# A change to a kernel

A Trainium2 kernel in raw Bass. Each change is traced through the code before it is run; then its result is given, and at the end why.

## The inputs

From the reference program:

~~~python
D_MODEL = 1024
BATCH = 1
SEQ = 256
DEPTH = 2
N_A_LAYERS = DEPTH // 2
N_B_LAYERS = DEPTH - N_A_LAYERS
N_DENSE = (DEPTH + 1) // 2
N_MOE = DEPTH // 2
HGRN_HEADS = 8
HGRN_HEAD_DIM = D_MODEL // HGRN_HEADS
HGRN_CHUNK = 64
NSA_HEADS = 16
NSA_KV_HEADS = 4
NSA_HPG = NSA_HEADS // NSA_KV_HEADS
NSA_HEAD_DIM = D_MODEL // NSA_HEADS
N_BRANCH = 3
CMP_BLOCK = 32
CMP_STRIDE = 16
CMP_HIDDEN = 256
SLC_BLOCK = 64
SLC_TOP = 16
WINDOW = 512
Q_BLOCK = 128
REL_BUCKETS = 32
REL_MAX_DIST = 2048
FFN_DIM = 2816
N_EXPERTS = 8
TOP_K = 2
EXPERT_DIM = 3584
NORM_EPS = 1e-6
NEG_INF = -1e30
FORCE_BONUS = 1e4
kernel_name = "hybrid_hgrn2_nsa_yoco_moe"
_drawn_inputs = setup_inputs
def setup_inputs(seed: int = 0) -> dict:
    key = jax.random.key(seed)
    ks = jax.random.split(key, 32)
    f32 = jnp.float32
    H, dh, G = NSA_HEADS, NSA_HEAD_DIM, NSA_KV_HEADS
    def nrm(k, shape, fan_in):
        return jax.random.normal(k, shape, f32) * fan_in ** -0.5
    def gain(k, shape):
        return 1.0 + 0.02 * jax.random.normal(k, shape, f32)
    return {
        'x': jax.random.normal(ks[0], (BATCH, SEQ, D_MODEL), f32),
        'norm_mix_g': gain(ks[1], (DEPTH, D_MODEL)),
        'norm_ffn_g': gain(ks[2], (DEPTH, D_MODEL)),
        'a_w_in': nrm(ks[3], (N_A_LAYERS, D_MODEL, 4 * D_MODEL), D_MODEL),
        'a_w_out': nrm(ks[4], (N_A_LAYERS, D_MODEL, D_MODEL), D_MODEL),
        'a_onorm_g': gain(ks[5], (N_A_LAYERS, HGRN_HEAD_DIM)),
        'lb_param': 0.1 * jax.random.normal(ks[6], (DEPTH, D_MODEL), f32),
        'kv_norm_g': gain(ks[7], (D_MODEL,)),
        'w_kv': nrm(ks[8], (D_MODEL, N_BRANCH * 2 * G * dh), D_MODEL),
        'k_norm_g': gain(ks[9], (N_BRANCH, dh)),
        'cmp_pos_k': 0.02 * jax.random.normal(ks[10], (CMP_BLOCK, dh), f32),
        'cmp_w1_k': nrm(ks[11], (CMP_BLOCK * dh, CMP_HIDDEN), CMP_BLOCK * dh),
        'cmp_w2_k': nrm(ks[12], (CMP_HIDDEN, dh), CMP_HIDDEN),
        'cmp_pos_v': 0.02 * jax.random.normal(ks[13], (CMP_BLOCK, dh), f32),
        'cmp_w1_v': nrm(ks[14], (CMP_BLOCK * dh, CMP_HIDDEN), CMP_BLOCK * dh),
        'cmp_w2_v': nrm(ks[15], (CMP_HIDDEN, dh), CMP_HIDDEN),
        'b_w_in': nrm(ks[16], (N_B_LAYERS, D_MODEL, H * dh + N_BRANCH * H), D_MODEL),
        'b_w_out': nrm(ks[17], (N_B_LAYERS, H * dh, D_MODEL), H * dh),
        'b_qnorm_g': gain(ks[18], (N_B_LAYERS, dh)),
        'rel_bias': 0.2 * jax.random.normal(ks[19], (REL_BUCKETS, H), f32),
        'ffn_w_gu': nrm(ks[20], (N_DENSE, D_MODEL, 2 * FFN_DIM), D_MODEL),
        'ffn_w_down': nrm(ks[21], (N_DENSE, FFN_DIM, D_MODEL), FFN_DIM),
        'moe_router': nrm(ks[22], (N_MOE, D_MODEL, N_EXPERTS), D_MODEL),
        'moe_w_gu': nrm(ks[23], (N_MOE, N_EXPERTS, D_MODEL, 2 * EXPERT_DIM), D_MODEL),
        'moe_w_down': nrm(ks[24], (N_MOE, N_EXPERTS, EXPERT_DIM, D_MODEL), EXPERT_DIM),
    }
def setup_inputs(seed=0):
    import zlib
    import numpy as np
    out = dict(_drawn_inputs(seed))
    spreads = {}
    factors = {'kv_norm_g': 5.87,
     'k_norm_g': 4.062,
     'cmp_pos_k': 22.76,
     'cmp_pos_v': 35.645,
     'b_qnorm_g': 3.703}
    for name, (base, spread) in spreads.items():
        noise = np.random.default_rng([zlib.crc32(name.encode()), seed]).standard_normal(out[name].shape)
        drawn = base * np.exp(spread * noise) if base else spread * noise
        out[name] = __import__('jax').numpy.asarray(drawn.astype(out[name].dtype))
    for name, factor in factors.items():
        out[name] = (out[name] * factor).astype(out[name].dtype)
    return out
~~~

## The kernel

This version passes the check below. Parts that the changes do not touch are left out, as marked.

~~~python
import math
from contextlib import ExitStack
import numpy as np
import concourse.bass as bass
from concourse import mybir
F32 = mybir.dt.float32
F32R = mybir.dt.float32r
I32 = mybir.dt.int32
U32 = mybir.dt.uint32
ALU = mybir.AluOpType
ACT = mybir.ActivationFunctionType
AX = mybir.AxisListType
P = 128
D = 1024
KC = D // P
T = 256
TT = T // P
BANKS = 8
RING, SLOT = 6, 2048
PAIRS = 3
# ... lines 21 to 52 left out
ITEM = tile_chunks("gate", 0) + tile_chunks("up", 0) + tile_chunks("gate", 1) + tile_chunks("dn", 0, range(KC // 2))
ITEM += tile_chunks("up", 1) + tile_chunks("dn", 0, range(KC // 2, KC)) + tile_chunks("dn", 1)
# ... lines 55 to 103 left out
def job_table():
    used, jobs, turn = [0] * BANKS, {}, [0]
    def job(name, bank=None, among=range(BANKS)):
        if bank is None:
            bank = among[turn[0] % len(among)]
            turn[0] += 1
        jobs[name] = (bank, used[bank])
        used[bank] += 1
# ... lines 112 to 131 left out
    for tt in range(TT):
        for a in range(2):
            job(("O", tt, a), (3, 2, 4, 5)[2 * tt + a])
    for b in range(2, 4):
        job(("g", b), b - 2)
    for b in range(4):
        job(("mixA", b), (0, 2, 3, 4)[b])
    for j in range(FFN // 256):
        job(("ga", j), 2 * (j % 2))
        job(("up", j), 2 * (j % 2) + 1)
    job(("biasw",), 0)
    job(("sum", 1), 7)
    for b in range(4):
        job(("down", b), 4 + b)
    turn[0] = 0
    job(("sum", 2))
    for b in range(2):
        job(("kv0", b))
# ... lines 150 to 185 left out
    for j in range(TILES):
        for a in range(GROUPS):
            inner(("gate", j, a), a)
            inner(("up", j, a), GROUPS + a)
# ... lines 190 to 193 left out
def stream_table():
    names = [(n, b) for n in ("f", "i", "q", "g", "mixA") for b in range(4)]
    for j in range(FFN // 256 + 1):
        if j < FFN // 256:
            names += [("ga", j), ("up", j)]
# ... lines 199 to 205 left out
    for n, name in enumerate(names):
# ... lines 207 to 213 left out
def trunk(nc, ins, out):
    J, JBASE, JTURN, JPER = job_table()
    HALVES, RAW, RAW_BASE, PAIR, PAIR_BASE = stream_table()
    CPOS, CWIDTH = layout(constants())
    ctx = ExitStack()
    with ctx:
        def sb(name, shape, dt=F32):
            return ctx.enter_context(nc.sbuf_tensor(name, shape, dt))
        def sem(name):
            return ctx.enter_context(nc.semaphore(name))
        ring = sb("ring", [P, RING, SLOT])
        with nc.sbuf_tensor("more", [P, 2 * PAIRS, SLOT], F32) as more:
            pass
        w_hi = sb("w_hi", [P, PAIRS, SLOT], F32R)
# ... lines 228 to 235 stand in the diff
        hT = sb("hT", [P, KC, T])
        xn = sb("xn", [P, KC, T])
        const = sb("const", [P, CWIDTH])
        cols = sb("cols", [P, ROWS])
        rstd = sb("rstd", [P, T])
        eps = sb("eps", [P, 1])
        w_router = sb("w_router", [P, KC, E])
        w_gate = sb("w_gate", [P, KC, 3 * HB])
        x_gain = sb("x_gain", [P, KC])
        w2 = sb("w2", [P, 2, 2, 2, DH])
        tb = sb("tb", [BUCKETS + 1, HB])
# ... lines 247 to 251 left out
        arena = sb("arena", [P, AR])
        ps = ctx.enter_context(nc.psum_tensor("ps", [P, BANKS, 512], F32))
# ... lines 254 to 259 left out
        def area(at, *shape, parts=P):
            n = int(np.prod(shape))
            assert at + n <= AR, (at, n)
            v = arena[0:parts, at:at + n]
            if len(shape) == 1:
                return v
            letters = "abcd"[:len(shape)]
            return v.rearrange(f"p ({' '.join(letters)}) -> p {' '.join(letters)}",
                               **{x: s for x, s in zip(letters[1:], shape[1:])})
# ... lines 269 to 287 left out
        STATE_AT.update({(1, 1): 10752, (2, 1): 3072, (3, 1): 3584, (4, 1): 11264, (5, 1): 11776, (6, 1): 14936, (7, 1): 6144})
        def state(g, a):
            if STATE_AT[g, a] is None:
                return xn[:, 2 * g - 2:2 * g, :].rearrange("p a t -> p (a t)").rearrange("p (h e) -> p h e", e=P)
            return area(STATE_AT[g, a], 4, P)
# ... lines 293 to 298 stand in the diff
        QT = area(0, KC, T)
        KT = area(2048, 2, G, T)
        raw0 = area(4096, 4, T)
        key_scaled = area(0, 2, 2, T)
        tok_scale, tok_minus = area(15108, TT), area(15110, TT)
# ... lines 304 to 359 left out
        bank_full = [sem(f"bank_full{b}") for b in range(BANKS)]
        bank_free = [sem(f"bank_free{b}") for b in range(BANKS)]
        slot_ready = [sem(f"slot_ready{s}") for s in range(RING)]
        x_loaded, const_loaded = [sem(f"x_loaded{tt}") for tt in range(TT)], sem("const_loaded")
        gains_loaded, ident_loaded, x_rstd_ready, x_unit_ready = sem("gains_loaded"), sem("ident_loaded"), sem("x_rstd_ready"), sem("x_unit_ready")
        unit_turned = sem("unit_turned")
        rows_loaded, small_loaded = sem("rows_loaded"), sem("small_loaded")
        onehot_loaded, ones_row = sem("onehot_loaded"), sem("ones_row")
        eps_set = sem("eps_set")
# ... lines 369 to 374 stand in the diff
        silu_done, hidden_made, gate_folded, pool_added = [sem(n) for n in ("silu_done", "hidden_made", "gate_folded", "pool_added")]
        act_step, dve_step, pool_step = sem("act_step"), sem("dve_step"), sem("pool_step")
        lb_diff, lb_ready, fgate_ready = sem("lb_diff"), sem("lb_ready"), sem("fgate_ready")
        logf_ready, k_ready, cum_ready = sem("logf_ready"), sem("k_ready"), sem("cum_ready")
        mid_ready, end_ready = sem("mid_ready"), sem("end_ready")
# ... lines 380 to 399 left out
        def free_bank(eng, job):
            b, k = J[job]
            if k:
                eng.wait_ge(bank_free[b], k)
            return b
        def filled(eng, job):
            b, k = J[job]
            eng.wait_ge(bank_full[b], k + 1)
            return b
# ... lines 409 to 423 left out
        SPLIT = [n for n in HALVES if n in PAIR]
        PAIR_USER = {m: [n for n in SPLIT if PAIR[n][0] == m] for m in range(PAIRS)}
        def make_hi(eng, name):
            src = raw_arrived(eng, name)
            m, k = PAIR[name]
            if k:
                halves_used(eng, PAIR_USER[m][k - 1])
            eng.activation(w_hi[:, m, :], src, ACT.Copy).then_inc(hi_ready[m], 1)
        def make_lo(eng, name):
            m, k = PAIR[name]
            eng.wait_ge(hi_ready[m], k + 1)
            eng.tensor_tensor(w_lo[:, m, :], ring[:, RAW[name][0], :], w_hi[:, m, :].bitcast(F32), ALU.subtract).then_inc(lo_ready[m], 1)
        def columns(part):
            return slice(part * 2048 // PARTS, (part + 1) * 2048 // PARTS)
        def hi_part(eng, name, part):
            src = raw_arrived(eng, name)
            m, k = PAIR[name]
            halves_used(eng, PAIR_USER[m][k - 1])
            last = eng.activation(w_hi[:, m, columns(part)], src[:, columns(part)], ACT.Copy)
            if part == PARTS - 1:
                last.then_inc(hi_ready[m], 1)
        def lo_part(eng, name, part):
            m, k = PAIR[name]
            eng.wait_ge(hi_ready[m], k + 1)
            last = eng.tensor_tensor(w_lo[:, m, columns(part)], ring[:, RAW[name][0], columns(part)], w_hi[:, m, columns(part)].bitcast(F32),
                                     ALU.subtract)
            if part == PARTS - 1:
                last.then_inc(lo_ready[m], 1)
# ... lines 452 to 460 left out
        def pair_ready(eng, name):
            m, k = PAIR[name]
            eng.wait_ge(lo_ready[m], k + 1)
# ... lines 464 to 481 left out
        def item_chunk_used(eng, m, i):
            if m in FILLS:
                b, n = bank_count(FILLS[m], i)
                eng.wait_ge(bank_full[b], n + 1)
# ... lines 486 to 499 left out
        block = ctx.enter_context(nc.Block())
        @block.sync
        def _(sp):
# ... lines 503 to 510 left out
            def slot_read(old):
                if old in PAIR:
                    sp.wait_ge(lo_ready[PAIR[old][0]], PAIR[old][1] + 1)
# ... lines 514 to 582 left out
            def after_dense(m, i):
# ... lines 584 to 588 left out
                elif m < RING + ONCE:
                    sp.wait_ge(x_lo_ready, 24)
# ... lines 591 to 611 left out
        def _(pool):
# ... lines 613 to 616 left out
            for b in range(4):
# ... lines 618 to 620 left out
                pool.tensor_scalar(v, v, -1.0, 1.0, ALU.mult, ALU.add).then_inc(k_ready, 1)
# ... lines 622 to 628 left out
            def add_squares(s):
                pool.wait_ge(squared, 4 * s)
                pool.tensor_tensor(xn[:, 0:4, :], xn[:, 0:4, :], xn[:, 4:8, :], ALU.add).then_inc(pool_added, 1)
                pool.wait_ge(pool_added, s)
                pool.tensor_tensor(xn[:, 0:2, :], xn[:, 0:2, :], xn[:, 2:4, :], ALU.add).then_inc(squares_added, 1)
# ... lines 634 to 749 left out
            def keep_rows(i):
# ... lines 751 to 758 left out
                pool.tensor_tensor(spare, spare, spare, ALU.add).then_inc(rows_free, 1)
# ... lines 760 to 771 left out
        def heads_out(act, n):
            k = filled(act, ("OT", n))
            tt, j = units[8 * n][0], n % 2
            act.activation(OT[:, 4 * j:4 * j + 4, P * tt:P * tt + P], ps[:, k, :].rearrange("p (c t) -> p c t", c=4),
                           ACT.Copy).then_inc(bank_free[k], 1)
        @block.scalar
        def _(act):
# ... lines 779 to 787 left out
            def scaled_hi(sources, gain):
                filled(act, (sources, 3))
                for b in range(4):
# ... lines 791 to 793 left out
                    last.then_inc(x_hi_ready, 1)
# ... lines 795 to 797 left out
            def token_factors(s):
# ... lines 799 to 805 left out
                act.activation(rstd[:, :], rstd[:, :], ACT.Exp, scale=-0.5).then_inc(rstd_ready, 1)
            def x_hi_of(v):
                act.activation(x_hi[:, v[0]], v[1], ACT.Copy).then_inc(x_hi_ready, 1)
# ... lines 809 to 815 left out
            for c in range(KC):
                act.wait_ge(unit_turned, c // 2 + 1)
                last = act.activation(x_hi[:, T * c:T * c + T], ps[:, 4 + c // 2, T * (c % 2):T * (c % 2) + T], ACT.Copy,
                                      scale=cols[:, ROW_MIX + c:ROW_MIX + c + 1])
                if c % 2 == 1:
                    last.then_inc(x_hi_ready, 1)
# ... lines 822 to 834 left out
            for b in range(4):
                k = filled(act, ("i", b))
                act.activation(VA[:, :, 256 * b:256 * b + 256], ps[:, k, :].rearrange("p (a n) -> p a n", a=TT), ACT.Copy).then_inc(bank_free[k], 1)
# ... lines 838 to 851 left out
            def keys_out(a):
                act.wait_ge(ke_ready, 2 * a + 2)
                for tt in range(TT):
                    k = filled(act, ("KH", tt, a))
                    act.activation(KH[:, a, tt, :, :], ps[:, k, :].rearrange("p (h d) -> p h d", h=4), ACT.Copy).then_inc(bank_free[k], 1)
            def first_state(a):
                k = filled(act, ("U", 0, a, 0))
                act.activation(state(1, a), ps[:, k, :].rearrange("p (h e) -> p h e", e=P), ACT.Copy).then_inc(bank_free[k], 1)
# ... lines 860 to 863 left out
            def heads_hi(b):
                act.wait_ge(o_turned, b + 1)
                act.activation(o_hi[:, 512 * b:512 * b + 512], ps[:, 6 + b % 2, :], ACT.Copy,
                               scale=cols[:, ROW_O:ROW_O + 1]).then_inc(x_hi_ready, 1)
# ... lines 868 to 893 left out
            refill(make_hi, act, ("g", 3))
            act.preload_act_table_set("natural_log_exp_and_others")
            for b in range(3):
                refill_after(make_hi, act, ("mixA", b))
            scaled_hi("mixA", ROW_FFN)
# ... lines 899 to 909 stand in the diff
                act.activation(SG[:, j % 2, :], gate_scaled[:, j % 2, :], ACT.Silu).then_inc(silu_done, 1)
                act.wait_ge(hidden_made, j + 1)
                if j >= 2:
                    halves_used(act, ("dn", j - 2))
                act.activation(hid[:, j % 2, 0, :], HF[:, j % 2, :], ACT.Copy).then_inc(hid_hi, 1)
                refill(make_hi, act, ("up", j))
# ... lines 916 to 924 left out
            for br in (1, 2):
# ... lines 926 to 929 left out
                if br == 1:
                    act.wait_ge(rstd_ready, 2)
                for tt in range(TT):
                    last = act.activation(VB[:, br - 1, tt, :], ps[:, k, 256 * tt:256 * tt + 256], ACT.Copy, scale=tok_scale[:, tt:tt + 1])
# ... lines 934 to 970 left out
            act.activation(GH[:, :, :], turned_hid[:, :, 0:G * NCMP], ACT.Copy).then_inc(gelu_done, 1)
            for m in range(2):
                blocks = turned_hid[:, m, 64:BOTH].rearrange("p (g n) -> p g n", g=G)
                last = act.activation(GHV[:, m, :].rearrange("p (g h n) -> p g h n", g=G, h=HP),
                                      blocks.unsqueeze(2).to_broadcast([P, G, HP, NCMP]), ACT.Copy)
# ... lines 976 to 979 left out
            act.activation(KCT, ps[:, k, 0:G * NCMP], ACT.Copy).then_inc(bank_free[k], 1)
            for s in range(len(units) + LAG):
# ... lines 982 to 998 left out
                if 1 <= s <= len(units) and not both_on_pool(s - 1):
# ... lines 1000 to 1002 left out
                    act.activation(v, v, ACT.Copy, scale=RW[:, u, 0:1]).then_inc(p_ready, 1)
                if s >= LAG:
                    u = s - LAG
                    if units[u][0]:
# ... lines 1007 to 1009 left out
                        act.activation(PTB[:, u % 4, :], ps[:, k, :], ACT.Copy).then_inc(bank_free[k], 1)
                    elif u % 2 == 1:
                        k = filled(act, ("PT", u - 1))
                        pv_release(act, u - 4)
                        act.activation(PTB[:, u % 4 - 1:u % 4 + 1, 0:T], ps[:, k, :].rearrange("p (u n) -> p u n", u=2), ACT.Copy).then_inc(bank_free[k], 1)
# ... lines 1015 to 1027 left out
            def tokens_copied(n):
                act.activation(acc[:, n // 2, 512 * (n % 2):512 * (n % 2) + 512], ps[:, HTOK[n], :], ACT.Copy).then_inc(bank_free[HTOK[n]], 1)
# ... lines 1030 to 1052 left out
            act.activation(x_mark, eps[:, :], ACT.Copy).then_inc(x_ready, 1)
# ... lines 1054 to 1056 left out
            with act.Fori(0, n_items) as i:
                for j in range(TILES):
                    if j:
                        act.wait_ge(hidden_turned, i * TILES + j)
                    for a in range(GROUPS):
                        b, k = bank_count(("gate", j, a), i)
                        act.wait_ge(bank_full[b], k + 1)
                        act.activation(SU[:, a, :], ps[:, b, 0:QUARTER], ACT.Silu).then_inc(bank_free[b], 1)
                for n in range(2):
                    b, k = bank_count(("y", n), i)
                    act.wait_ge(bank_full[b], k + 1)
# ... lines 1068 to 1070 left out
                    act.activation(yt[:, groups, :], ps[:, b, 0:PIECE * (2 - n)].rearrange("p (a d) -> p a d", d=PIECE), ACT.Copy).then_inc(bank_free[b], 1)
        @block.vector
        def _(dve):
# ... lines 1074 to 1091 left out
            for c in range(KC):
                dve.wait_ge(x_hi_ready, c // 2 + 1)
# ... lines 1094 to 1096 left out
                if c % 2 == 1:
                    last.then_inc(x_lo_ready, 1)
            def x_lo_of(v):
                x_pieces[0] += 1
                dve.wait_ge(x_hi_ready, x_pieces[0])
                dve.tensor_tensor(x_lo[:, v[0]], v[1], x_hi[:, v[0]].bitcast(F32), ALU.subtract).then_inc(x_lo_ready, 1)
            x_pieces = [4]
# ... lines 1104 to 1106 left out
            def scaled_lo(gain):
                for b in range(4):
                    x_pieces[0] += 1
                    dve.wait_ge(x_hi_ready, x_pieces[0])
# ... lines 1111 to 1113 left out
                    last.then_inc(x_lo_ready, 1)
            per_token = rstd[:, :].unsqueeze(1).to_broadcast([P, 2, T])
            def by_token(bank):
                return ps[:, bank, :].rearrange("p (m t) -> p m t", m=2)
# ... lines 1118 to 1125 left out
            for h in range(HEADS_A):
                evacuated(dve, ("f", h // 2))
                dve.tensor_scalar(FG[:, h, :], FG[:, h, :], lbs[:, 2, h:h + 1], lbs[:, 1, h:h + 1], ALU.mult, ALU.add).then_inc(fgate_ready, 1)
# ... lines 1129 to 1134 left out
            for b in range(4):
                dve.wait_ge(logf_ready, b + 1)
                for h in (2 * b, 2 * b + 1):
                    dve.tensor_tensor_scan(BC[:, h, :], K("restart"), QM[:, h, :], 0.0, ALU.mult, ALU.add).then_inc(cum_ready, 1)
# ... lines 1139 to 1151 left out
            def states(tt, a):
                dve.wait_ge(dec_ready, a + 1)
                for c in range(PER_TILE):
# ... lines 1155 to 1159 left out
                    for n in range(4):
                        at = (4 * a + n) * NCH + g
                        last = dve.scalar_tensor_tensor(state(g + 1, a)[:, n, :], state(g, a)[:, n, :], dec[:, at:at + 1],
                                                        ps[:, k, P * n:P * n + P], ALU.mult, ALU.add)
# ... lines 1164 to 1177 left out
            def heads_lo(b):
                x_pieces[0] += 1
                dve.wait_ge(x_hi_ready, x_pieces[0])
                dve.scalar_tensor_tensor(o_lo[:, 512 * b:512 * b + 512], ps[:, 6 + b % 2, :], cols[:, ROW_O:ROW_O + 1],
                                         o_hi[:, 512 * b:512 * b + 512].bitcast(F32), ALU.mult, ALU.subtract).then_inc(x_lo_ready, 1)
# ... lines 1183 to 1213 left out
            def residual(name):
                for b in range(4):
                    k = filled(dve, (name, b))
                    v = hT[:, 2 * b:2 * b + 2, :]
                    dve.tensor_tensor(v, v, ps[:, k, :].rearrange("p (c t) -> p c t", c=2), ALU.add).then_inc(bank_free[k], 1)
                    if (name, b) in PAIR and (name, b) != ("mixA", 3):
                        refill(make_lo, dve, (name, b))
                    if name == "mixB" and b == 2:
                        dve.wait_ge(tok_squared, 2)
                        dve.tensor_scalar(tok_part, tok_ssq[:, 0, :], 1.0 / D, EPS, ALU.mult, ALU.add).then_inc(tok_part_ready, 1)
                for b in range(4):
                    evacuated(dve, (name, b))
            residual("mixA")
            scaled_lo(ROW_FFN)
# ... lines 1228 to 1240 stand in the diff
                dve.wait_ge(silu_done, j + 1)
                dve.tensor_tensor(HF[:, j % 2, :], SG[:, j % 2, :], up_scaled[:, j % 2, :], ALU.mult).then_inc(hidden_made, 1)
                dve.wait_ge(hidden_made, j + 1)
                dve.wait_ge(hid_hi, j + 1)
                dve.tensor_tensor(hid[:, j % 2, 1, :], HF[:, j % 2, :], hid[:, j % 2, 0, :].bitcast(F32), ALU.subtract).then_inc(hid_lo, 1)
                refill(make_lo, dve, ("up", j))
# ... lines 1247 to 1253 left out
            for b in range(2):
                refill(make_lo, dve, ("kv0", b))
                dve.wait_ge(rstd_ready, 2)
                k = filled(dve, ("kv0", b))
                dve.tensor_tensor(raw0[:, 2 * b:2 * b + 2, :], by_token(k), per_token, ALU.mult).then_inc(bank_free[k], 1)
            dve.tensor_scalar(tok_minus, tok_scale, -1.0, None, ALU.mult)
            for br in (1, 2):
                k = filled(dve, ("k", br))
                dve.tensor_tensor(key_scaled[:, br - 1, :, :], by_token(k), per_token, ALU.mult).then_inc(bank_free[k], 1)
# ... lines 1263 to 1275 left out
            def query_scaled(b):
                k = filled(dve, ("qB", b))
                dve.tensor_tensor(QT[:, 2 * b:2 * b + 2, :], by_token(k), per_token, ALU.mult).then_inc(bank_free[k], 1)
            query_scaled(0)
            refill(make_lo, dve, ("qB", 0))
            for s in range(2):
                dve.wait_ge(shifted, 16 * 8)
                for g in range(G):
# ... lines 1284 to 1286 left out
                    dve.tensor_tensor(RC[:, s, :, NCMP * g:NCMP * g + NCMP], src,
                                      cols[:, at:at + CMP // 2].unsqueeze(2).to_broadcast([P, CMP // 2, NCMP]),
                                      ALU.add).then_inc(rc_ready, 1)
# ... lines 1290 to 1292 left out
            link(dve.tensor_scalar(gates, gates, 1.0, None, ALU.add))
# ... lines 1294 to 1300 left out
            def biased(s):
# ... lines 1302 to 1307 left out
                dve.tensor_tensor(lb, ps[:, k, 0:2 * w].rearrange("p (b t) -> p b t", b=2),
                                  BD[:, h:h + 1, T - w:T].to_broadcast([P, 2, w]), ALU.add).then_inc(bank_free[k], 1)
# ... lines 1310 to 1316 left out
            def cmp_scores(tt):
# ... lines 1318 to 1324 left out
                dve.tensor_tensor(pc[:, :, 0:reach], ps[:, k, 0:HB * NCMP].rearrange("p (h m) -> p h m", m=NCMP)[:, :, 0:reach],
                                  bass.AP(BD.tensor, BD.offset + ends, [BD.ap[0], [T, HB], [STRIDE, reach]]),
                                  ALU.add).then_inc(bank_free[k], 1)
# ... lines 1328 to 1389 left out
            dve.tensor_tensor(mask, oh[:, :, 0, :], oh[:, :, 1, :], ALU.add).then_inc(mask_ready, 1)
# ... lines 1391 to 1420 left out
            with dve.Fori(0, n_items) as i:
                for j in range(TILES):
                    for a in range(GROUPS):
# ... lines 1424 to 1426 left out
                        dve.wait_ge(bank_full[b], k + 1)
# ... lines 1428 to 1440 left out
            for a in range(2):
                for tt in range(TT):
# ... lines 1443 to 1445 left out
                    last = dve.scalar_tensor_tensor(acc[:, tt, :], picked_rows[tt][a], tw[:, tt, a + 1:a + 2], acc[:, tt, :], ALU.mult, ALU.add)
# ... lines 1447 to 1451 left out
        @block.tensor
        def _(pe):
            ident, ones, halves = K("ident"), K("ones"), K("halves")
            def mm(o, w, x, start, stop, **kw):
                return pe.matmul(o, w, x, start=start, stop=stop, **kw)
            pe.wait_ge(ident_loaded, 16)
            pe.wait_ge(gains_loaded, 16)
            b = free_bank(pe, ("rows", 0))
            pe.transpose(ps[:, b, 0:2 * KC], rows[0:2 * KC, :], ident[0:2 * KC, 0:2 * KC]).then_inc(bank_full[b], 1)
            for tt in range(TT):
                pe.wait_ge(x_loaded[tt], 16)
                for n in range(2):
                    b = free_bank(pe, ("xT", 2 * tt + n))
                    for c in range(4):
                        last = pe.transpose(ps[:, b, P * c:P * c + P], x_in[:, tt, P * (4 * n + c):P * (4 * n + c) + P], ident)
                    last.then_inc(bank_full[b], 1)
# ... lines 1468 to 1476 left out
            def token_product(b, tt, at, n, x, w, start, stop):
                for r in range(0, P, 32):
                    last = mm(ps[r:r + 32, b, at:at + n], x[:, P * tt + r:P * tt + r + 32], w, start, stop, skip_group_check=True)
                return last
            def norm_sum(s):
                b = free_bank(pe, ("sum", s))
                pe.wait_ge(squares_added, s)
                for c in range(2):
                    last = mm(ps[:, b, 0:T], ones, xn[:, c, :], c == 0, c == 1)
# ... lines 1486 to 1489 left out
                last.then_inc(bank_full[b], 1)
            def split_product(o, w, x, start, stop, **kw):
                mm(o, w[0], x[0], start, False, **kw)
                mm(o, w[0], x[1], False, False, **kw)
                return mm(o, w[1], x[0], False, stop, **kw)
            def parts(pair, f):
                return [f(v) for v in pair]
            def x_part(c, tokens=slice(0, T)):
                return [v[:, T * c + tokens.start:T * c + tokens.stop] for v in (x_hi, x_lo)]
            x_pieces = [0]
            def project(name, wait_x):
                x_parts = (o_hi, o_lo) if name[0] == "mixA" else (x_hi, x_lo)
                slot, k = PAIR[name]
                b = free_bank(pe, name)
                def sweep(weights, part, first, final):
                    for m in range(2):
                        for c in range(KC):
                            if wait_x and m == 0 and c % 2 == 0 and weights is w_hi:
                                pe.wait_ge(x_lo_ready if part else x_hi_ready, x_pieces[0] + c // 2 + 1)
                            last = mm(ps[:, b, T * m:T * m + T], weights[:, slot, 256 * c + P * m:256 * c + P * m + P], x_parts[part][:, T * c:T * c + T],
                                      first and m == 0 and c == 0, final and m == 1 and c == KC - 1, skip_group_check=True)
                    return last
                pe.wait_ge(hi_ready[slot], k + 1)
                sweep(w_hi, 0, True, False)
                sweep(w_hi, 1, False, False)
                pe.wait_ge(lo_ready[slot], k + 1)
# ... lines 1516 to 1521 stand in the diff
                for tt in range(TT):
                    if tt:
                        for step in between_tiles:
                            heads_turned(step)
# ... lines 1526 to 1528 left out
                last.then_inc(bank_full[b], 1)
            def dense(name):
                for b in range(4):
                    project((name, b), b == 0)
            project(("f", 0), True)
            pe.wait_ge(rows_loaded, 16 * 10)
            pe.wait_ge(const_loaded, 16)
            b = free_bank(pe, ("rows", 1))
            pe.transpose(ps[:, b, 0:ROWS], rows[0:ROWS, :], ident[0:ROWS, 0:ROWS]).then_inc(bank_full[b], 1)
            for b in range(1, 4):
                project(("f", b), False)
            for b in range(4):
                project_tokens(("i", b))
            def keys_turned(a):
                pe.wait_ge(ke_ready, 2 * a + 2)
                for tt in range(TT):
                    b = free_bank(pe, ("KH", tt, a))
                    for n in range(4):
                        last = pe.transpose(ps[:, b, P * n:P * n + P], KE[:, 4 * a + n, P * tt:P * tt + P], ident)
                    last.then_inc(bank_full[b], 1)
            def updates(tt, a):
# ... lines 1550 to 1553 left out
                banks = [free_bank(pe, ("U", tt, a, c)) for c in chunks]
                for n in range(4):
                    h = 4 * a + n
                    for c, b in zip(chunks, banks):
                        r = slice(CH * c, CH * c + CH)
                        last = mm(ps[:, b, P * n:P * n + P], KH[r, a, tt, n, :], VA[r, tt, P * h:P * h + P], True, True)
                        if n == 3:
                            last.then_inc(bank_full[b], 1)
            def chunk_scores():
# ... lines 1563 to 1565 left out
                b = free_bank(pe, ("A",))
                for tt in range(TT):
                    for h in range(HEADS_A):
                        at = CH * (HEADS_A * tt + h)
                        for c in range(PER_TILE):
                            v = slice(P * tt + CH * c, P * tt + CH * c + CH)
                            last = mm(ps[CH * c:CH * c + CH, b, at:at + CH], KM[:, h, v], QM[:, h, v], True, True)
                last.then_inc(bank_full[b], 1)
            def chunk_values(tt, a):
                b = free_bank(pe, ("O", tt, a))
                for n in range(4):
                    h = 4 * a + n
                    for c in range(PER_TILE):
                        r = slice(CH * c, CH * c + CH)
                        mm(ps[r, b, P * n:P * n + P], AM[r, HEADS_A * tt + h, :], VA[r, tt, P * h:P * h + P], n == 0, False, skip_group_check=True)
            def state_values(tt, a):
# ... lines 1582 to 1585 left out
                for n in range(4):
                    h = 4 * a + n
                    for c in chunks:
                        g = PER_TILE * tt + c
                        last = mm(ps[CH * c:CH * c + CH, b, P * n:P * n + P], QS[:, h, CH * g:CH * g + CH], state(g, a)[:, n, :], False, n == 3,
                                  skip_group_check=True)
                last.then_inc(bank_full[b], 1)
            def heads_turned(b):
                if b >= 2:
                    pe.wait_ge(x_lo_ready, 4 + b - 1)
# ... lines 1596 to 1605 left out
            project(("q", 0), False)
            keys_turned(0)
            project(("q", 1), False)
            updates(0, 0)
            project(("q", 2), False)
            updates(1, 0)
            keys_turned(1)
            project(("q", 3), False)
# ... lines 1614 to 1634 left out
            def down(j):
                pair = pair_ready(pe, ("dn", j))
                pe.wait_ge(hid_lo, j + 1)
                for k in range(2):
                    first, final = j == 0 and k == 0, j == FFN // 256 - 1 and k == 1
                    h = [hid[:, j % 2, part, T * k:T * k + T] for part in range(2)]
                    for m in range(KC):
                        b = J[("down", m // 2)][0]
                        w = [v[:, D * k + P * m:D * k + P * m + P] for v in pair]
                        last = split_product(ps[:, b, T * (m % 2):T * (m % 2) + T], w, h, first and m % 2 == 0, final, skip_group_check=True)
                        if final and m % 2 == 1:
                            last.then_inc(bank_full[b], 1)
                if j < FFN // 256 - 1:
# ... lines 1648 to 1655 stand in the diff
                    for n in range(4):
                        free_bank(pe, ("down", n))
                if j:
                    down(j - 1)
            pe.wait_ge(onehot_loaded, 16)
            b = free_bank(pe, ("biasw",))
            mm(ps[0:HB, b, :], tb[:, :], OH[:, 0:2 * T], True, True).then_inc(bank_full[b], 1)
            project(("kv0", 0), True)
            project(("kv0", 1), False)
            norm_sum(2)
            for br in (1, 2):
                project(("k", br), False)
                project_tokens(("v", br))
                pe.wait_ge(sq_b, br)
                b = free_bank(pe, ("ksum", br))
                mm(ps[:, b, :], halves, ksq[br - 1], True, True).then_inc(bank_full[b], 1)
            pe.wait_ge(gate_folded, 1)
            b = free_bank(pe, ("gate",))
# ... lines 1674 to 1676 left out
            last.then_inc(bank_full[b], 1)
            dense("qB")
            for n in range(4):
                pe.wait_ge(query_squared, n + 1)
                b = free_bank(pe, ("qsum", n))
                mm(ps[:, b, :], halves, qsq[:, 2 * n:2 * n + 2, :], True, True).then_inc(bank_full[b], 1)
            def cmp_scores(tt, piece):
                pe.wait_ge(norm_b, 5)
                b = J[("LC", tt)][0] if piece else free_bank(pe, ("LC", tt))
                for j in range(HB // 4 * piece, HB // 4 * piece + HB // 4):
                    last = mm(ps[:, b, 2 * NCMP * j:2 * NCMP * j + 2 * NCMP], QT[:, j, P * tt:P * tt + P],
                              KCZ[:, 2 * j // HP, :, :], True, True)
                if piece:
                    last.then_inc(bank_full[b], 1)
            def scores(u):
# ... lines 1692 to 1694 left out
                for n in range(2):
                    free_bank(pe, ("L", u + n))
                for n in range(2):
                    half, b = slice(DH * n, DH * n + DH), J[("L", u + n)][0]
                    mm(ps[:, b, 0:2 * w].rearrange("p (b t) -> p b t", b=2), QT[half, h // 2, P * tt:P * tt + P],
                       KT[half, 0:2, h // HP, 0:w], True, True).then_inc(bank_full[b], 1)
            def cmp_turned(tt):
                pe.wait_ge(pc_ready, ORDER.index(tt) + 1)
                b = free_bank(pe, ("PCT", tt))
                for a in range(2):
                    last = pe.transpose(ps[0:ROWS_C, b, P * a:P * a + P], PC[:, tt, 8 * a:8 * a + 8, :].rearrange("p h n -> p (h n)"), ident)
                last.then_inc(bank_full[b], 1)
            def turned(u):
# ... lines 1708 to 1712 left out
                b = free_bank(pe, ("PT", u)) if turned_with(u) == u else J[("PT", turned_with(u))][0]
# ... lines 1714 to 1717 left out
                if tt or u % 2 == 1:
                    last.then_inc(bank_full[b], 1)
            def values(u):
# ... lines 1721 to 1723 left out
                if u % 8 == 0:
                    free_bank(pe, ("OT", u // 8))
# ... lines 1726 to 1728 left out
                mm(ps[:, b, out_at:out_at + P], VCZ[:, h // 2, :], PCT[:, tt, h // 8, :], True, False, skip_group_check=True)
                for n in range(2):
                    evacuated(pe, ("PT", turned_with(u + n)))
                for br in range(2):
                    for s in range(tt + 1):
                        at = P * ((tt + 1) * br + s)
                        final = br == 1 and s == tt
                        for n in range(2):
                            last = mm(ps[DH * n:DH * n + DH, b, out_at:out_at + P], VB[:, br, s, DH * g:DH * g + DH],
                                      PTB[:, (u + n) % 4, at:at + P], False, final, skip_group_check=True)
                            if final:
                                last.then_inc(bank_full[b] if (u + n) % 8 == 7 else pv_done, 1)
            pe.wait_ge(rc_ready, 2 * G)
            b = free_bank(pe, ("hid",))
            for half in range(2):
# ... lines 1744 to 1748 left out
                last.then_inc(w1_used if half == 0 else bank_full[b], 1)
# ... lines 1750 to 1755 left out
            last.then_inc(bank_full[b], 1)
# ... lines 1757 to 1760 left out
            last.then_inc(bank_full[b], 1)
# ... lines 1762 to 1766 left out
            last.then_inc(bank_full[b], 1)
            pe.wait_ge(sq_b, 3)
            b = free_bank(pe, ("kcsum",))
            mm(ps[:, b, 0:G * NCMP], halves, kcsq, True, True).then_inc(bank_full[b], 1)
# ... lines 1771 to 1795 left out
            def residual_turned(half):
                for n in (half, half + 2):
# ... lines 1798 to 1800 left out
                    last.then_inc(bank_full[b], 1)
# ... lines 1802 to 1808 left out
            logits(range(KC // 2, KC)).then_inc(bank_full[J[("logits",)][0]], 1)
# ... lines 1810 to 1814 left out
            mm(ps[:, b, 2 * E:3 * E], ones, mask[:, 1, :], False, True, skip_group_check=True).then_inc(bank_full[b], 1)
            def gather(n):
# ... lines 1817 to 1821 left out
                last.then_inc(bank_full[b], 1)
# ... lines 1823 to 1828 left out
            def item_products(i):
# ... lines 1830 to 1833 left out
                def input_chunk(m, kind, j, c):
                    w = chunk_arrived(pe, m, i)
                    for a in range(GROUPS):
# ... lines 1837 to 1840 left out
                        if c == KC - 1:
                            last.then_inc(bank_full[b], 1)
                    if m not in FILLS:
                        last.then_inc(chunk_used, 1)
                def down_row(j, r):
                    first, final = j == 0 and r == 0, j == TILES - 1 and r == ROWS_DN - 1
                    for a in range(GROUPS):
# ... lines 1848 to 1856 left out
                        if final and a:
                            last.then_inc(bank_full[b], 1)
# ... lines 1859 to 1895 left out
~~~

## The check

Each version is built for the chip and then run in the instruction-level simulator with its race detector on. The run must end, and the outputs must be finite and agree with the reference within bounds. A version can fail by a data race, a semaphore race, a deadlock, NaN or inf, wrong values, a read of memory that it has not written, or a refusal by the build. The simulator fills memory that was never written with NaN and refuses most reads of bytes that still belong to an earlier tile. The race detector takes semaphore waits and drains, with what follows from them, as order. Queue order serves between TensorE's matmuls and transposes, except in the row-tile case below; on another engine it does not order a compute instruction's write after an earlier compute instruction's read, whatever the distance. It also counts as data races, when nothing orders them, two engines on one PSUM bank and 32-partition quadrant, reads included; two matmuls from different row tiles of one tiling mode into one bank and quadrant; and two Pool instructions in which different Q7 cores both read or both write the same 16 partitions, the cores being counted from each operand's start partition. A wait on an engine's compute instruction covers its earlier compute instructions. Most reads of SBUF or PSUM bytes last written under another tensor's name are refused, padding included.

## Change 1, to the kernel above

~~~diff
--- before.py
+++ after.py
@@ -228,8 +228,8 @@
         w_lo = sb("w_lo", [P, PAIRS, SLOT], F32R)
         with nc.sbuf_tensor("between", [P, 2, KC * T], F32) as between:
             pass
-        x_hi = sb("x_hi", [P, KC * T], F32R)
-        x_lo = sb("x_lo", [P, KC * T], F32R)
+        x_both = sb("x_both", [P, 2, KC * T], F32R)
+        x_hi, x_lo = x_both[:, 0, :], x_both[:, 1, :]
         with nc.sbuf_tensor("silu_g", [P, KC, T], F32) as silu_g:
             pass
         hid = sb("hid", [P, 2, 2, 512], F32R)
@@ -293,6 +293,7 @@
         HF = area(0, 2, 512)
         SG = area(1024, 2, 512)
         gate_scaled, up_scaled = area(3000, 2, 512), area(4100, 2, 512)
+        gate_cross, up_cross = area(7000, 2, T), area(7512, 2, T)
         OH = area(2048, 2 * T, parts=BUCKETS + 1)
         biasrow = area(6400, 2 * T, parts=HB)
         OT = xn
@@ -369,6 +370,7 @@
         hi_ready = [sem(f"hi_ready{m}") for m in range(PAIRS)]
         lo_ready = [sem(f"lo_ready{m}") for m in range(PAIRS)]
         half_used, w1_used = sem("half_used"), sem("w1_used")
+        gate_cross_out, up_cross_out, gate_sum, up_sum = sem("gate_cross_out"), sem("up_cross_out"), sem("gate_sum"), sem("up_sum")
         x_hi_ready, x_lo_ready, hid_hi, hid_lo = sem("x_hi_ready"), sem("x_lo_ready"), sem("hid_hi"), sem("hid_lo")
         squared, rstd_ready, squares_added = sem("squared"), sem("rstd_ready"), sem("squares_added")
         keys_scaled, query_squared = sem("keys_scaled"), sem("query_squared")
@@ -899,11 +901,18 @@
             refill_after(make_hi, act, ("mixA", 3))
             square_all()
             for j in range(FFN // 256):
-                filled(act, ("ga", j))
+                b = filled(act, ("ga", j))
+                if j:
+                    act.wait_ge(gate_sum, j)
+                act.activation(gate_cross, ps[:, b:b + 2, T:2 * T], ACT.Copy).then_inc(gate_cross_out, 1)
                 refill(make_hi, act, ("ga", j))
                 if j == 0:
                     token_factors(1)
                     act.preload_act_table_set("silu_and_others")
+                b = filled(act, ("up", j))
+                if j:
+                    act.wait_ge(up_sum, j)
+                act.activation(up_cross, ps[:, b:b + 2, T:2 * T], ACT.Copy).then_inc(up_cross_out, 1)
                 if j >= 2:
                     act.wait_ge(hidden_made, j - 1)
                 evacuated(act, ("ga", j))
@@ -1228,13 +1237,21 @@
             refill(make_lo, dve, ("mixA", 3))
             for j in range(FFN // 256):
                 k = filled(dve, ("ga", j))
-                dve.wait_ge(rstd_ready, 1)
+                dve.wait_ge(gate_cross_out, j + 1)
                 if j >= 2:
                     dve.wait_ge(silu_done, j - 1)
-                dve.tensor_tensor(gate_scaled[:, j % 2, :].rearrange("p (m t) -> p m t", m=2), by_token(k), per_token, ALU.mult).then_inc(bank_free[k], 1)
+                v = gate_scaled[:, j % 2, :].rearrange("p (m t) -> p m t", m=2)
+                dve.tensor_tensor(v, ps[:, k:k + 2, 0:T], gate_cross, ALU.add).then_inc(gate_sum, 1)
+                dve.wait_ge(gate_sum, j + 1)
+                dve.wait_ge(rstd_ready, 1)
+                dve.tensor_tensor(v, v, per_token, ALU.mult).then_inc(bank_free[k], 1)
                 refill(make_lo, dve, ("ga", j))
                 k = filled(dve, ("up", j))
-                dve.tensor_tensor(up_scaled[:, j % 2, :].rearrange("p (m t) -> p m t", m=2), by_token(k), per_token, ALU.mult).then_inc(bank_free[k], 1)
+                dve.wait_ge(up_cross_out, j + 1)
+                v = up_scaled[:, j % 2, :].rearrange("p (m t) -> p m t", m=2)
+                dve.tensor_tensor(v, ps[:, k:k + 2, 0:T], up_cross, ALU.add).then_inc(up_sum, 1)
+                dve.wait_ge(up_sum, j + 1)
+                dve.tensor_tensor(v, v, per_token, ALU.mult).then_inc(bank_free[k], 1)
                 evacuated(dve, ("up", j))
                 if j >= 2:
                     dve.wait_ge(hid_hi, j - 1)
@@ -1516,6 +1533,32 @@
                 sweep(w_lo, 0, False, True).then_inc(bank_full[b], 1)
                 if wait_x:
                     x_pieces[0] += 4
+            def project_halves(name, wait_x):
+                slot, k = PAIR[name]
+                b = free_bank(pe, name)
+                both = x_both[:, :, :].rearrange("p a (c t) -> p a c t", t=T)
+                def block(weights, m, c):
+                    return weights[:, slot, 256 * c + P * m:256 * c + P * m + P]
+                pe.wait_ge(hi_ready[slot], k + 1)
+                if wait_x:
+                    for part, arrived in enumerate((x_hi_ready, x_lo_ready)):
+                        for m in range(2):
+                            for c in range(KC):
+                                if m == 0 and c % 2 == 0:
+                                    pe.wait_ge(arrived, x_pieces[0] + c // 2 + 1)
+                                mm(ps[:, b + m, T * part:T * part + T], block(w_hi, m, c), both[:, part, c, :], part == 0 and c == 0, False,
+                                   skip_group_check=True)
+                    x_pieces[0] += 4
+                else:
+                    for m in range(2):
+                        for c in range(KC):
+                            mm(ps[:, b + m, :].rearrange("p (a t) -> p a t", a=2), block(w_hi, m, c), both[:, :, c, :], c == 0, False,
+                               skip_group_check=True)
+                pe.wait_ge(lo_ready[slot], k + 1)
+                for m in range(2):
+                    for c in range(KC):
+                        last = mm(ps[:, b + m, 0:T], block(w_lo, m, c), both[:, 0, c, :], False, c == KC - 1, skip_group_check=True)
+                last.then_inc(bank_full[b], 1)
             def project_tokens(name, between_tiles=()):
                 pair = pair_ready(pe, name)
                 b = free_bank(pe, name)
@@ -1648,8 +1691,8 @@
                     last.then_inc(half_used, 1)
             for j in range(FFN // 256 + 1):
                 if j < FFN // 256:
-                    project(("ga", j), j == 0)
-                    project(("up", j), False)
+                    project_halves(("ga", j), j == 0)
+                    project_halves(("up", j), False)
                 if j == 0:
                     norm_sum(1)
                 if j == 1:
~~~

### Trace

1. Hunks in order.
 - `x_both` `[P, 2, KC*T]` F32R replaces the tensors `x_hi` and `x_lo`, which become views of it.
 - Arena views `gate_cross` at 7000..7512 and `up_cross` at 7512..8024, words per partition.
 - Four new semaphores: `gate_cross_out`, `up_cross_out`, `gate_sum`, `up_sum`.
 - ACT, FFN loop: two new PSUM copies from `ps[:, b:b + 2, T:2 * T]`, plus waits.
 - DVE, FFN loop: each scaled product becomes an add of `ps[:, k:k + 2, 0:T]` and a cross view, then a multiply in place.
 - PE: new `project_halves`, writing `ps[:, b + m, ...]` for m = 0, 1.
 - PE: `ga` and `up` call it in place of `project`.
 - `job_table` has no hunk.

2. `x_both`. Two tensors of 2048 words become one of 4096, so the size is unchanged. The old users slice `x_hi[:, v[0]]` and `x_hi[:, T*c:T*c+T]`; these work on an access pattern whose last dim is 2048. Writers and readers both go through `x_both`, so no byte is read under a foreign name. Closed.

3. Operands. Matmul moving operand `both[:, :, c, :]`: 128 partitions, `[2, 256]` with step 2048, 512 columns. Output `ps[:, b + m, :]` viewed as `[2, 256]` is 512 fp32, one bank. Both are within the limits in the Trainium skill's TensorE page. The ACT copy reads two banks, 256 words in each; the Advanced Details page allows several PSUM banks in one read. Each DVE add has one PSUM input and one SBUF input, so the limit of one PSUM tensor input holds. Output `v` is `[P, 2, 256]`, matching. Legal.

4. Accumulation flags inside one call. In the `wait_x` form, part 0, c = 0 starts each of banks b and b+1, which clears the whole bank's bits. Part 1 then writes columns 256..511 without start: bits clear, so the first write overwrites and later ones add. In the other form c = 0 starts all 512 columns. The `w_lo` sweep adds into columns 0..255. Cross columns hold hi·lo, and the sum on DVE gives the three products. Sound for one call alone.

5. Which banks does each call own? `job(("ga", j), 2 * (j % 2))` and `job(("up", j), 2 * (j % 2) + 1)` remain as they were, and `free_bank` returns the single bank b. With b and b+1 written:
 - ga0: banks 0, 1. up0: banks 1, 2.
 - ga1: banks 2, 3. up1: banks 3, 4.
 - ga2: 0, 1; up2: 1, 2; ga3: 2, 3; up3: 3, 4; the pattern repeats to j = 10 (FFN 2816 / 256 = 11 trips): ga10 on 0, 1 and up10 on 1, 2.
 Each consecutive pair of jobs shares a bank. Does a wait keep them apart?

6. ga0 against up0 on bank 1. ga0 ends with `last.then_inc(bank_full[b], 1)` on bank 0. ACT then runs `act.activation(gate_cross, ps[:, b:b + 2, T:2 * T], ...)`, reading banks 0 and 1, and DVE reads `ps[:, 0:2, 0:T]`. The release is `.then_inc(bank_free[k], 1)` with k = 0, so on `bank_free[0]`.
 PE goes straight on to `project_halves(("up", 0), False)`. Its `free_bank` waits on `bank_free[1]` for the count of earlier bank 1 jobs; ga0 is not one of them. Its first matmul, m = 0 and c = 0, has start set and writes all of bank 1.

7. Could the weight waits supply the order by accident? up0 waits `hi_ready[slot]` and later `lo_ready[slot]`. With three pairs, each refill fills the slot that the finished name frees, so up0, three names after mixA 2, takes that slot. ACT does `refill_after(make_hi, act, ("mixA", b))` for b < 3 before `scaled_hi("mixA", ROW_FFN)`, and DVE refills mixA 2 inside `residual`. Both precede the FFN loop, hence precede the gate copy. The definition of `refill` is left out, but any later source would still fail: up0 must finish before `norm_sum(1)`, since PE issues them in that order; `norm_sum(1)` feeds `token_factors(1)`, which produces `rstd_ready`. DVE waits `rstd_ready` 1 before its multiply releases bank 0. So even if up0 waited for that release there would be no such edge available; it does not wait for it. The copy and the DVE add themselves are not ordered against up0 by any printed wait.

8. Other shared banks.
 - Bank 1 again: ACT's `up_cross` copy reads banks 1, 2 after `filled(act, ("up", 0))`. For j = 0 no wait on `gate_sum` precedes it; for j > 0 its waits for `gate_sum` j and `up_sum` j cover only the adds of earlier trips. DVE's gate add of the same trip reads banks 0, 1. `token_factors(1)` at j = 0 does not wait for the DVE add in the printed lines. Two engines reading one bank and quadrant is also a conflict by the PSUM page, reads included.
 - Bank 2: ga1 waits `bank_free[2]`, which up0 never increments (it releases bank 1), while ACT and DVE read up0's second half there.
 - Bank 4: up1 and up3 write it with start, but bank 4 is `("down", 0)`. down(0) and down(1) have accumulated there before up3, so its start clears and overwrites them. That alone would give wrong values, as would up0 overwriting ga0's second half in bank 1.

9. Deadlock. ACT trip 0: `bank_full[0]`, copy, refill, `token_factors(1)`, `bank_full[1]`, copy. PE trip 0: ga0, up0, norm_sum(1), needing nothing from the new semaphores. DVE waits `gate_cross_out` 1, adds, waits `gate_sum` 1, then `rstd_ready` 1. Trip 1: ACT waits `gate_sum` 1, already given. Trip 10: ACT waits `gate_sum` 10, given by DVE's trip 9. No cycle.

10. Semaphores and cross buffers. Each new semaphore has one incrementing engine and monotone counts 1..11. `gate_cross` is rewritten only after `gate_sum` j, and DVE reads it after `gate_cross_out` j+1. The in-place multiply waits for its own add. Closed. Earlier owners of arena 7000..8024 sit partly in lines left out, so nothing is concluded about them.

11. Weighing. Nothing printed points to a build refusal or a hang. The overlap of ga and up banks is certain from the bank numbers, and the first instance is trip 0: PE's up0 write into bank 1 against ACT and DVE reads of ga0 from bank 1. It is an unordered access and a bank conflict, ahead of the wrong sums that follow from the overwritten halves and from bank 4. The forecast is a data race.

Verdict before the run: it fails with a data race (chance of passing: 2 in 100).

### Result

The version failed with a data race.

~~~text
PsumBankConflict: PSUM bank conflict (core 0): Activation READ(ps) and the earlier PE WRITE(ps) both use PSUM bank 1, partitions 0-31, and nothing orders them: the earlier instruction is PE instruction #1333 and engine Activation is only synchronized with PE instructions through #1314.
Prior Instruction I-5127 :  PE Matmult out=[dt.float32@ps_set+512:[[4096, 128], [1, 256]]] in=[dt.float32r@x_both_set+512:[[4096, 128], [1, 256]], dt.float32r@w_lo_set+512:[[6144, 128], [1, 128]]] start_tensor_calc=False stop_tensor_calc=False tile_size=(128, 128) tile_position=(0, 0) 
Current Instruction I-1787 : ACT Activation wait:S[bank_full0]>=10 out=[dt.float32@arena_set+7000:[[15500, 128], [1, 512]]] in=[dt.float32@ps_set+256:[[4096, 128], [512, 2], [1, 256]], 0, 1, 0] func=ActivationFunctionType.Copy  update:S[gate_cross_out]++1
~~~

## Trying a fix

Step 6 found it: PE #1333 writes word 512, bank 1, for up0's `w_lo` sweep, unordered with I-1787's `gate_cross` copy. Step 8's overlaps share the cause. The repair gives `ga` banks 0-1 and `up` banks 2-3, and waits for old owners of banks 1 and 3.

~~~diff
--- before.py
+++ after.py
@@ -138,6 +138,6 @@
         job(("mixA", b), (0, 2, 3, 4)[b])
     for j in range(FFN // 256):
-        job(("ga", j), 2 * (j % 2))
-        job(("up", j), 2 * (j % 2) + 1)
+        job(("ga", j), 0)
+        job(("up", j), 2)
     job(("biasw",), 0)
     job(("sum", 1), 7)
@@ -1692,4 +1692,7 @@
             for j in range(FFN // 256 + 1):
                 if j < FFN // 256:
+                    if j == 0:
+                        evacuated(pe, ("g", 3))
+                        evacuated(pe, ("mixA", 2))
                     project_halves(("ga", j), j == 0)
                     project_halves(("up", j), False)
~~~

Each `bank_free` release follows the DVE add and ACT copy over both banks, so the next trip is ordered. After the loop, `hid_lo` 11 orders banks 1 and 3. Single buffering adds no printed cycle: trip j+1 needs only DVE's trip j. The remaining risks are earlier or later owners of arena 7000..8024 and left-out lines that might assume the old banks; both seem less likely than a pass. Chance of passing: 77 in 100.

The patched version passed the check.

The run confirms that fixed bank pairs with these releases cure the race under the check; the patched version was not run on a chip. Both new waits repeat order that ga0's waits already give, the `mixA` one through `x_lo_ready`, the `g` one through `x_hi_ready`. The definition of `evacuated`, which both waits use, is left out. The patch gives up alternating banks between trips. "trip j+1 needs only DVE's trip j" is too narrow: `project_halves` also waits for `hi_ready`, which ACT gives.

## Why change 1 failed

A wait on `bank_free[b]` protects only the banks whose readers precede its increments. `free_bank` looks up one bank per job, while `project_halves` writes two. Before the change `project` wrote one bank per job, so the one count was enough.

A chip can be harmed when the two accesses overlap in time: the Trainium skill's PSUM page reports `PSUM_COLLISION` and wrong read data for TensorE writing while ScalarE reads one bank and quadrant. Not run.

The trace in hindsight. Steps 5 and 6 decided it. Step 5 is false in "Each consecutive pair of jobs shares a bank": up1 holds 3, 4 and ga2 holds 0, 1, which share none; ga j with up j, and up0 with ga1, do share. Step 7's weight-refill order rests on the left-out `refill`, though the message agrees that ACT is ordered with PE only through #1314. Its reason why any later source would still fail is too wide: a `hi_ready` that ACT gave between the gate copy and `token_factors(1)` would put up0 behind that copy and would not need `rstd_ready`, though it would not put up0 behind DVE's gate add, which also reads bank 1; the circle that it describes needs a signal that itself waits for `norm_sum(1)`, such as the release of bank 0. Step 8's last fault, up1 and up3 in bank 4 beside `("down", 0)`, was not reached; the patched version lacks it, since ga and up then stay in banks 0 to 3.

To carry over. When a job's output grows from one PSUM bank to two, list both banks of every job and check that the next job in each bank waits for something that follows the reads of that bank. A table keyed on the first bank alone gives this for the second bank where the jobs that share the second also share the first, as in the patch; elsewhere check that the awaited release, or another wait, follows the reads of the second bank.
